# A change to a kernel

A Trainium2 kernel in Tile. Each change is traced through the code before it is run; then its result is given, and at the end why.

## The inputs

From the reference program:

~~~python
D_MODEL = 1024
BATCH = 1
SEQ = 1024
DEPTH = 1
DEC_BATCH = 8
DEC_SEQ = 1
PAST_LEN = 8192
PAGE_SIZE = 128
D_CONV = D_MODEL
CONV_A_W = 3
N_HEADS = 8
HEAD_K = 128
HEAD_V = 128
D_K = N_HEADS * HEAD_K
D_V = N_HEADS * HEAD_V
D_QKV = 2 * D_K + D_V
CONV_B_W = 4
CHUNK = 64
EPS = 1e-6
IN_SIZES = (D_CONV, D_CONV, D_CONV, D_CONV, D_QKV, D_V, N_HEADS, N_HEADS, D_MODEL, D_MODEL)
IN_COLS = sum(IN_SIZES)
kernel_name = "hybrid_shortconv_gdn_decode_step"
_drawn_inputs = setup_inputs
def setup_inputs(seed: int = 0) -> dict:
    key = jax.random.key(seed)
    ks = jax.random.split(key, 24)
    f32 = jnp.float32
    def nrm(k, shape, s):
        return jax.random.normal(k, shape, f32) * s
    dt = jnp.exp(jax.random.uniform(ks[14], (DEPTH, N_HEADS), f32, np.log(1e-3), np.log(1e-1)))
    dt_bias = dt + jnp.log(-jnp.expm1(-dt))
    return {
        "x_prompt": nrm(ks[0], (BATCH, SEQ, D_MODEL), 1.0),
        "x_sample": nrm(ks[1], (DEC_BATCH, DEC_SEQ, D_MODEL), 1.0),
        "c_prompt": nrm(ks[2], (BATCH, D_MODEL), 1.0),
        "c_sample": nrm(ks[3], (DEC_BATCH, D_MODEL), 1.0),
        "state_conv_a": nrm(ks[4], (DEPTH, DEC_BATCH, CONV_A_W - 1, D_CONV), 1.0),
        "state_conv_qkv": nrm(ks[5], (DEPTH, DEC_BATCH, CONV_B_W - 1, D_QKV), 1.0),
        "state_delta": nrm(ks[6], (DEPTH, DEC_BATCH, N_HEADS, HEAD_K, HEAD_V), 0.1),
        "ada_w": nrm(ks[7], (DEPTH, D_MODEL, 3 * D_MODEL), 0.5 * D_MODEL ** -0.5),
        "ada_b": nrm(ks[8], (DEPTH, 3 * D_MODEL), 0.01),
        "norm_pre": 1.0 + nrm(ks[9], (DEPTH, D_MODEL), 0.05),
        "w_in": nrm(ks[10], (DEPTH, D_MODEL, IN_COLS), D_MODEL ** -0.5),
        "conv_a_w": nrm(ks[11], (DEPTH, CONV_A_W, D_CONV), CONV_A_W ** -0.5),
        "conv_b_w": nrm(ks[12], (DEPTH, CONV_B_W, D_QKV), CONV_B_W ** -0.5),
        "a_log": jnp.log(jax.random.uniform(ks[13], (DEPTH, N_HEADS), f32, 1.0, 16.0)),
        "dt_bias": dt_bias,
        "onorm_w": 1.0 + nrm(ks[15], (DEPTH, HEAD_V), 0.05),
        "w_out_a": nrm(ks[16], (DEPTH, D_CONV, D_MODEL), D_CONV ** -0.5),
        "w_out_b": nrm(ks[17], (DEPTH, D_V, D_MODEL), D_V ** -0.5),
        "w_o": nrm(ks[18], (DEPTH, D_MODEL, D_MODEL), D_MODEL ** -0.5),
        "norm_post": 1.0 + nrm(ks[19], (DEPTH, D_MODEL), 0.05),
    }
def setup_inputs(seed=0):
    import zlib
    import numpy as np
    out = dict(_drawn_inputs(seed))
    spreads = {}
    factors = {'ada_b': 2.714, 'onorm_w': 6.181, 'norm_post': 3.626}
    for name, (base, spread) in spreads.items():
        noise = np.random.default_rng([zlib.crc32(name.encode()), seed]).standard_normal(out[name].shape)
        drawn = base * np.exp(spread * noise) if base else spread * noise
        out[name] = __import__('jax').numpy.asarray(drawn.astype(out[name].dtype))
    for name, factor in factors.items():
        out[name] = (out[name] * factor).astype(out[name].dtype)
    return out
~~~

## The kernel

This version passes the check below. Parts that the changes do not touch are left out, as marked.

~~~python
from contextlib import ExitStack
import concourse.bass as bass
import concourse.tile as tile
from concourse import mybir
from concourse.masks import make_identity
from concourse._compat import with_exitstack
F32 = mybir.dt.float32
F32R = mybir.dt.float32r
I32 = mybir.dt.int32
AF = mybir.ActivationFunctionType
ALU = mybir.AluOpType
PSUM = bass.MemoryType.PSUM
DRAM = bass.MemoryType.DRAM
P = 128
D = 1024
NK = 8
S = 1024
NB = 8
NT = S + NB
NH = 8
C = 128
NC = S // C
# ... lines 23 to 25 left out
CW = 3 + S + 4 * NB
CY = S + 4 * NB
UW = 2 + S + 3 * NB
UY = S + 3 * NB
# ... lines 30 to 36 stand in the diff
NSL, NSR = 22, 7
# ... lines 38 to 44 stand in the diff
X_LEAD = 4
X_NEXT = 8
# ... lines 47 to 54 left out
class Sched:
    def __init__(self):
        self.clk = dict.fromkeys(("V", "A", "PE", "GP", "SY", "DMA"), 0.0)
        self.cur = None
        self.chain = True
        self.table = None
        self.cold, self.run = True, 0.0
    def note(self, eng, cost, lat=0.0):
        if self.cur:
            ready = self.cur.t + (CROSS if self.cur.eng != eng else 0.0 if eng == "PE" else SAME)
        else:
            ready = self.clk["PE"] + CROSS if eng in "VA" else 0.0
        t = max(self.clk[eng], ready)
        if eng == "PE" and self.cold:
            if t > self.clk[eng] + 300.0:
                self.run = t
            if t < self.run + 3400.0:
                cost *= 2.0
        end = t + cost
        self.clk[eng] = end
        if self.cur and self.chain:
            self.cur.t, self.cur.eng = end + lat, eng
    def dma(self, eng, size):
        t = max(self.clk[eng], self.cur.t if self.cur else self.clk["PE"]) + 60.0
        self.clk[eng] = t
        self.clk["DMA"] = max(self.clk["DMA"], t + 1100.0) + size / 360.0
        self.arrival = self.clk["DMA"] + 700.0
        if self.cur and self.chain:
            self.cur.t, self.cur.eng = self.arrival, eng
    def at(self, t):
        self.cur.t, self.cur.eng = max(self.cur.t, t), None
    def loose(self, on=True):
        self.chain = not on
    def join(self, *engs):
        self.cur.t = max([self.cur.t] + [self.clk[e] for e in engs])
        self.cur.eng = None
class Strand:
    def __init__(self, gen, t):
        self.gen, self.t, self.slk, self.eng, self.pe, self.pri = gen, t, 0.0, None, 0, 5
class Paced:
    def __init__(self, eng, name, sched):
        self._e, self._n, self._s = eng, name, sched
    def __getattr__(self, op):
        f = getattr(self._e, op)
        n, s = self._n, self._s
        def call(*args, **kw):
            r = f(*args, **kw)
            out = kw.get("out", args[0] if args else None)
            size = 1
            for d in out.shape[1:]:
                size *= d
            if op == "dma_start":
                s.dma(n, 4 * size * out.shape[0])
            elif n == "PE":
                if op == "transpose":
                    s.note(n, max(size, out.shape[0]) * 2 / 2.4 + 2.0)
                elif kw["rhs"].dtype == F32:
                    s.note(n, 4 * max(size, kw["lhsT"].shape[-1]) / 2.4 + 4.0)
                else:
                    s.note(n, max(size, out.shape[0]) / 2.4 + 2.0)
            elif n == "V":
                if op in ("tensor_scalar", "tensor_copy"):
                    s.note(n, 100.0 + size / 1.92)
                else:
                    s.note(n, 66.0 + size / 0.96)
            elif n == "A":
                func = kw.get("func")
                if func in (AF.Exp, AF.Silu, AF.Sigmoid) and func != s.table:
                    s.table = func
                    s.clk["A"] += 1283.0
                s.note(n, 80.0 + size / 1.2)
            else:
                s.note(n, 100.0 + size / 1.2)
            return r
        return call
# ... lines 130 to 137 left out
):
    nc = tc.nc
    sched = Sched()
    V, A, PE, GP, SY = (Paced(e, n, sched) for e, n in (
        (nc.vector, "V"), (nc.scalar, "A"), (nc.tensor, "PE"), (nc.gpsimd, "GP"), (nc.sync, "SY")))
    cpool = ctx.enter_context(tc.tile_pool(name="const", bufs=1, side="left"))
    wpool = ctx.enter_context(tc.tile_pool(name="weights", bufs=2, side="left"))
    dram = ctx.enter_context(tc.tile_pool(name="scratch", bufs=1, space=DRAM))
# ... lines 146 to 150 left out
    def tt(out, a, b, op):
        V.tensor_tensor(out=out, in0=a, in1=b, op=op)
# ... lines 153 to 158 left out
        V.scalar_tensor_tensor(out=out, in0=a, scalar=s, in1=b, op0=op0, op1=op1)
    def store(out, in_):
        sched.loose()
        SY.dma_start(out=out, in_=in_)
        sched.loose(False)
    def act(out, in_, func, **kw):
        A.activation(out=out, in_=in_, func=func, **kw)
    def split(hi, lo, src):
        A.copy(out=hi, in_=src)
        tt(lo, src, hi.bitcast(F32), ALU.subtract)
# ... lines 169 to 172 left out
        for _ in range(3):
# ... lines 174 to 192 left out
    GP.affine_select(out=triu, in_=ones, pattern=[[1, P]], compare_op=ALU.is_ge, fill=0.0, base=0,
                     channel_multiplier=-1)
    m_strict = cpool.tile([P, P], F32, name="m_strict")
    GP.memset(m_strict, 0.0)
    GP.affine_select(out=m_strict, in_=m_strict, pattern=[[-1, P]], compare_op=ALU.is_gt, fill=BIG, base=0,
                     channel_multiplier=1)
    m_causal = cpool.tile([P, P], F32, name="m_causal")
    GP.memset(m_causal, 0.0)
    GP.affine_select(out=m_causal, in_=m_causal, pattern=[[1, P]], compare_op=ALU.is_ge, fill=-BIG, base=0,
                     channel_multiplier=-1)
# ... lines 203 to 214 left out
    gc = cpool.tile([P, NC, NH], F32, name="gc")
    neg = {}
# ... lines 217 to 220 left out
    qs_s = cpool.tile([P, NH, NB, 2], F32, name="qs_s")
# ... lines 222 to 224 left out
    gsc = dram.tile([NC * NH, C], F32, name="gsc")
    smp = dram.tile([2, NB, NH], F32, name="smp")
# ... lines 227 to 244 left out
    bg = []
    def startup(jobs):
        sp = tc.alloc_tile_pool(name="start", bufs=1, side="left")
# ... lines 248 to 261 left out
        SY.dma_start(out=cx[0:NB, :], in_=c_sample)
        SY.dma_start(out=cx[NB:9, :], in_=c_prompt)
        SY.dma_start(out=xs[8], in_=x_sample[:, 0, :])
        A.dma_start(out=rows[0:24, :], in_=ada_b[0].rearrange("(t p) -> t p", p=P))
        A.dma_start(out=rows[24:32, :], in_=norm_pre[0].rearrange("(t p) -> t p", p=P))
        A.dma_start(out=rows[32:128, :], in_=conv_b_w[0].rearrange("w (t p) -> (w t) p", p=P))
        A.dma_start(out=rows2[0:24, :], in_=conv_a_w[0].rearrange("w (t p) -> (w t) p", p=P))
        A.dma_start(out=rows2[24:25, :], in_=onorm_w)
        aw, due, done = {}, {}, {}
# ... lines 271 to 310 left out
        V.tensor_copy(out=cT[:, :, 0:9], in_=pt[:, 0:128].rearrange("p (k n) -> p k n", n=16)[:, :, 0:9])
        A.copy(out=cP[:, :, 0:9], in_=cT[:, :, 0:9])
# ... lines 313 to 316 left out
        V.tensor_copy(out=vecs, in_=pt[:, 0:P])
        V.tensor_copy(out=vecs2, in_=pt[:, P:P + 25])
# ... lines 319 to 474 left out
        def main_gen():
            for k in range(NK):
# ... lines 477 to 480 left out
                _, hi, lo = wq[0]
# ... lines 482 to 502 left out
        for gen, pe, pri in ((load_gen(), 0, 0), (mod_gen(), 1, 1), (tr_gen(), 1, 2), (x8_gen(), 0, 2), (norm_gen(), 0, 3),
                             (mdl_gen(), 0, 4), (split_gen(), 0, 6), (main_gen(), 1, 7), (hist_gen(), 0, 8)):
            bg.append(Strand(gen, 0.0))
            bg[-1].pe, bg[-1].pri = pe, pri
        while bg:
            e = min(bg, key=lambda e: (max(e.t, sched.clk["PE"] if e.pe else 0.0), e.pri))
            t0 = e.t
# ... lines 510 to 513 left out
        sched.cold = False
        return pb, acc
    def step(e):
        sched.cur = e
        sched.chain = True
        try:
            v = next(e.gen)
            e.slk = SLK if v is None else v
        except StopIteration:
            bg.remove(e)
        sched.cur = None
        sched.chain = True
# ... lines 526 to 529 left out
    def start(gen):
        bg.append(Strand(gen, sched.cur.t if sched.cur else sched.clk["PE"]))
# ... lines 532 to 535 left out
    def force(cond):
        n = 0
        while not cond():
            e = min(bg, key=lambda e: e.t)
            sched.clk["PE"] = max(sched.clk["PE"], e.t)
            for e in list(bg):
                if e.t <= sched.clk["PE"]:
                    t0 = e.t
                    step(e)
                    if e.t == t0:
                        e.t += 100.0
            n += 1
# ... lines 548 to 553 stand in the diff
            self.extend(pool, tag, n, width)
        def extend(self, pool, tag, n, width):
            self.free += [(pool, f"{tag}{i}", width) for i in range(n)]
        def ready(self, n=1):
            return len(self.free) >= n
        def take(self, name, w):
# ... lines 560 to 566 stand in the diff
            self.held[id(v)] = (i, v)
            return v
        def give(self, v):
            self.free.append(self.held.pop(id(v))[0])
# ... lines 571 to 575 left out
    def when(*conds):
        while not all(c() for c in conds):
            yield
    wq = {}
    def w_load(jobs, i):
# ... lines 581 to 587 stand in the diff
        if i >= len(jobs):
            return
        e, n = wq[i], jobs[i][2]
        if not lo:
            e[1] = wpool.tile([P, NK, P], F32R, tag="whi", name="whi", bufs=2)
# ... lines 593 to 598 left out
    def run(jobs, first, stop):
        for i in range(first, stop):
            w_ap, c0, n, src, before, evac, after = jobs[i]
# ... lines 602 to 605 left out
            _, hi, lo = wq.pop(i)
            rh, rl = src()
            for gi, (g0, gn) in enumerate(GROUPS):
                ps = ps_main()
                for k in range(NK):
                    if isinstance(rh, Rows):
                        force(lambda: k in rh.rows)
                    PE.matmul(ps[:n, :gn], lhsT=hi[:, k, :n], rhs=rh[:, k, g0:g0 + gn], start=k == 0, stop=False)
                    PE.matmul(ps[:n, :gn], lhsT=hi[:, k, :n], rhs=rl[:, k, g0:g0 + gn], start=False, stop=False)
                    PE.matmul(ps[:n, :gn], lhsT=lo[:, k, :n], rhs=rh[:, k, g0:g0 + gn], start=False,
                              stop=k == NK - 1)
                    if k < NK - 1:
                        slot()
                    if gi == 1 and k in (1, 4) and i + 1 < stop:
                        w_split(jobs, i + 1, k == 4)
                evac(gi, g0, gn, ps)
                if gi == 2 and after:
                    after()
                slot()
    def drain_bg():
        force(lambda: not bg)
    x_src = lambda: (xh, xl)
    jobs = []
    def ba_gen():
# ... lines 630 to 643 left out
        SY.dma_start(out=al, in_=a_log.to_broadcast([P, NH]))
        SY.dma_start(out=db, in_=dt_bias.to_broadcast([P, NH]))
# ... lines 646 to 649 left out
        sq = ap_.tile([P, 9, NH], F32, name="sq")
# ... lines 651 to 654 left out
        act(u, u, AF.Exp, scale=-1.0)
        ts(sq, u, 2.0, op0=ALU.add)
        V.reciprocal(out=sq, in_=sq)
# ... lines 658 to 672 left out
        V.tensor_copy(out=gcf, in_=pt[:, 0:64])
        neg["gc"] = ngc = ap_.tile([P, NC, NH], F32, name="ngc")
# ... lines 675 to 683 left out
        V.tensor_copy(out=gcr, in_=pt[:64, 0:C])
        SY.dma_start(out=gsc, in_=gcr)
        act(u[:NB, 0, :], xg[:NB, 8, :], AF.Exp)
        SY.dma_start(out=smp[0], in_=u[:NB, 0, :])
        SY.dma_start(out=smp[1], in_=beta[:NB, 8, :])
        SY.dma_start(out=gbs.rearrange("p a b h -> p (a b h)"),
                     in_=smp.rearrange("a b h -> (a b h)").unsqueeze(0).to_broadcast([P, 2 * NB * NH]))
        flags["ba"] = True
    flags = {}
    nraw = [0]
    smpl = lambda a: a[:, S + 3:S + 3 + 29:4]
    busy = [False, False]
    def qkv_job(c0, t, ready, dst, post):
        ri = nraw[0] % 2
        nraw[0] += 1
        def evac(gi, g0, gn, ps):
            raw = raws[ri]
            if gi == 0:
                force(lambda: not busy[ri])
            win = raw[:, 3 + S:CW].rearrange("p (b w) -> p b w", w=4)
            n = min(gn, S - g0)
            A.copy(out=raw[:, 3 + g0:3 + g0 + n], in_=ps[:, :n])
            if gi == 2:
                GP.tensor_copy(out=win[:, :, 0:3], in_=hist_q[:, t, :].rearrange("p (b w) -> p b w", w=3))
            if n < gn:
                A.copy(out=win[:, :, 3], in_=ps[:, n:gn])
                A.copy(out=last_q[:, t, :], in_=ps[:, n - 3:gn])
        def after():
            busy[ri] = True
            start(gen())
        def gen():
            while not ready():
                yield
            d, raw = dst(), raws[ri]
            act(d, raw[:, 0:CY], AF.Copy, scale=tap_b(t, 0))
            yield 0.0
            for w in range(1, 4):
                for a, b in CHV:
                    stt(d[:, a:b], raw[:, w + a:w + b], tap_b(t, w), d[:, a:b], ALU.mult, ALU.add)
                yield 0.0
            busy[ri] = False
# ... lines 725 to 743 stand in the diff
        tt(DB, DA, wide(m_strict), ALU.max)
        yield
        tt(DA, DA, wide(m_causal), ALU.min)
# ... lines 747 to 768 stand in the diff
                    c = half * 4 + i
                    transpose(pt[:, i * C:(i + 1) * C], kq[:, src, c * C:(c + 1) * C])
                sched.loose()
                for i in range(4):
                    c = half * 4 + i
                    act(junk(), pt[:, i * C:(i + 1) * C], AF.Square, accum_out=sq[:, c:c + 1])
                if src == 0:
                    tt(kd[:, half * 4:half * 4 + 4, :], pt.rearrange("p (c d) -> p c d", d=C),
# ... lines 777 to 784 stand in the diff
        nx = bp.tile([P, NC], F32, tag="nx", name="nx", bufs=2)
        vs = bp.tile([P, NC], F32, tag="vs", name="vs", bufs=2)
        bh = beta[:, 0:NC, h]
        tt(vs, rk, bh, ALU.mult)
        stt(cB, vs, -1.0, rk, ALU.mult, ALU.mult)
# ... lines 790 to 798 stand in the diff
            yield
            for c2 in (2 * half, 2 * half + 1):
                pt = ps_aux().rearrange("p (c n) -> p c n", c=2)
                for i in range(2):
                    cs = slice((2 * c2 + i) * C - half * 512, (2 * c2 + i + 1) * C - half * 512)
                    for j, (l_, r_) in enumerate(((kh, kh), (kh, kl), (kl, kh))):
                        PE.matmul(pt[:, i, :], lhsT=l_[:, 0, cs], rhs=r_[:, :, cs], start=j == 0, stop=j == 2)
                sched.loose()
                for i in range(2):
                    c = 2 * c2 + i
# ... lines 809 to 816 stand in the diff
        for b in range(4):
# ... lines 818 to 828 stand in the diff
        for g in range(4):
# ... lines 830 to 836 stand in the diff
                c = half * 4 + i
                transpose(pt[:, i * C:(i + 1) * C], vT[:, c * C:(c + 1) * C])
            sched.loose()
            tt(vp[:, half * 4:half * 4 + 4, :], pt.rearrange("p (c d) -> p c d", d=C),
# ... lines 841 to 850 stand in the diff
        yield 0.0
        for j in range(31, 0, -1):
# ... lines 853 to 855 left out
            tt(tv, Tw[:, r0:8, j:j + 1].to_broadcast([P, n, j]),
               At[:, j:j + 1, 0:j].to_broadcast([P, n, j]), ALU.mult)
# ... lines 858 to 874 stand in the diff
            A.copy(out=U[bs, :, bs], in_=Un[bs])
        for b in range(2):
            bs = slice(32 * b, 32 * b + 32)
            A.copy(out=T11[bs, :, bs], in_=Tn[bs])
# ... lines 879 to 887 left out
        for p in (0, 1):
# ... lines 889 to 900 left out
            sched.loose()
            A.copy(out=U[b1, :, b2], in_=pt[b1, :, 0:32])
            A.copy(out=T11[b2, :, 0:32], in_=pt2[b2, :, 0:32])
            yield 0.0
        pt = ps_aux().rearrange("p (c j) -> p c j", j=64)
# ... lines 906 to 922 stand in the diff
            cs = slice(c * C, (c + 1) * C)
            if c == 0:
                X = vp[:, 0, :]
# ... lines 926 to 943 left out
            Sn = bp.tile([P, C], F32, tag="S", name="S", bufs=2)
# ... lines 945 to 949 left out
            sched.loose()
            A.copy(out=on[:, c, :], in_=po[:, 0:C])
# ... lines 952 to 957 stand in the diff
        stt(so, so, 1.0 / C, ssq, ALU.mult, ALU.add)
        ro = rsqrt(bp, so, P, NC, "ro", "o")
        yield
        tt(on, on, ro.unsqueeze(2).to_broadcast([P, NC, C]), ALU.mult)
# ... lines 962 to 964 left out
        sz = st["sz"]
        yb = on_
        for half in range(2):
            pt = ps_aux()
            for i in range(4):
                transpose(pt[:, i * C:(i + 1) * C], on[:, half * 4 + i, :])
            hs = slice(half * 512, (half + 1) * 512)
            sched.loose()
            stt(yb[:, hs], pt, onorm, sz[:, hs], ALU.mult, ALU.mult)
            yield
# ... lines 975 to 987 stand in the diff
            st["v"] = d
            start(delta_gen(h, st))
        qkv_job(COL_V + h * P, 16 + h, lambda: "q" in st and T4.ready(), lambda: T4.get("vT", CY), vpost)
        return st
# ... lines 992 to 1002 stand in the diff
        st = {}
        def after():
            store(sc[t], st["g"])
            T4.give(st["g"])
        def evac(gi, g0, gn, ps):
            if gi == 0:
                st["g"] = T4.take("gate", NT)
            A.copy(out=st["g"][:, g0:g0 + gn], in_=ps[:, :gn])
        jobs.append((w_in, col + t * P, P, x_src, None, evac, after))
    def branch_a_jobs(t):
        st = {}
# ... lines 1014 to 1030 left out
        def conv():
# ... lines 1032 to 1055 left out
        def z_after():
            tt(st["h"], st["h"], st["z"], ALU.mult)
            store(yAsc[t], st["h"])
            T4.give(st["z"])
            T4.give(st["h"])
        for col, ev, af in ((COL_H, h_evac, None), (COL_C, c_evac, c_after), (COL_B, b_evac, None),
# ... lines 1062 to 1075 stand in the diff
        tt(prod[:, 1], qq, qq, ALU.mult)
        tt(prod[:, 2], kk, qq, ALU.mult)
# ... lines 1078 to 1083 left out
        V.tensor_copy(out=qk, in_=pt[:, 2 * NB:3 * NB])
# ... lines 1085 to 1088 left out
        ks, fk, fq, egs = sm("ks"), sm("fk"), sm("fq"), sm("egs")
        tt(ks, kk, rk_, ALU.mult)
        tt(fk, rk_, eg_, ALU.mult)
        tt(fq, rq_, eg_, ALU.mult)
        tt(qk, qk, rk_, ALU.mult)
# ... lines 1094 to 1114 stand in the diff
        tt(r, v_s[:, h, :], r, ALU.subtract)
        tt(r, r, be_, ALU.mult)
        tt(o_, pqv[:, :, 1], fq, ALU.mult)
# ... lines 1118 to 1120 left out
        sched.cur.t += 4000.0
        yield
        pt = ps_aux()
        transpose(pt[:NB, 0:P], r)
# ... lines 1125 to 1132 stand in the diff
        for b in range(NB):
            act(rB[:, b, :], rB[:, b, :], AF.Copy, scale=ks[:, b:b + 1])
            stt(s0[:, b, :], s0[:, b, :], egs[:, b:b + 1], rB[:, b, :], ALU.mult, ALU.add)
            if b % 2:
                yield
        store(n_delta_s[0, :, h].rearrange("b d e -> d b e"), s0)
        T4.give(s0_)
# ... lines 1140 to 1146 stand in the diff
        t_ = bp.tile([P, W], F32, name="sn_t")
# ... lines 1148 to 1156 left out
    def conv_state_gen(branch):
# ... lines 1158 to 1163 left out
        for src, n, nt, o_p, o_s, row in (which,):
            for t0 in range(0, nt, 4):
# ... lines 1166 to 1170 left out
                lq = T4.get("lq", 512)
# ... lines 1172 to 1177 left out
    def rowgate_gen():
        pt = [ps_aux(), ps_aux()]
        for k in range(NK):
            yield from when(lambda: T4.ready(3))
            raw, hi, lo = (T4.get(n_, D) for n_ in ("rg_r", "rg_h", "rg_l"))
# ... lines 1183 to 1197 left out
        SY.dma_start(out=ab, in_=ada_b[:, 2 * D:3 * D].to_broadcast([9, D]))
        SY.dma_start(out=npw, in_=norm_post[:, 0:D].to_broadcast([9, D]))
# ... lines 1200 to 1211 left out
        flags["rg"] = True
    def side_gen():
        yield from conv_state_gen("a")
        yield from rowgate_gen()
    def hook(i, f):
# ... lines 1217 to 1231 stand in the diff
        branch_a_jobs(t)
    hook(iga, lambda: (start(sample_gen(NH - 1)), start(sample_norm_gen()), start(conv_state_gen("b"))))
# ... lines 1234 to 1237 left out
    def alloc(key, side):
        pools[key] = tc.alloc_tile_pool(name=key, bufs=1, side=side)
# ... lines 1240 to 1242 left out
        for key in list(range(SG, NK)) + ["B"]:
# ... lines 1244 to 1255 left out
    def weight_gen(raw):
        sums = {}
        for n, (key, p, g) in enumerate(UNITS):
            a11, a12, a21, a22 = ((key, o, hf, g) for o in range(2) for hf in range(2))
            src = {"P1": a11, "P2": a12, "P6": a11, "P7": a21, "P4": a22, "P5": None, "P3": a12}[p]
# ... lines 1261 to 1263 left out
            hi, lo = (v.rearrange("p k c -> p (k c)") for v in (hi_, lo_))
            v = raw[src] if src else sums.pop(g)
            A.copy(out=hi, in_=v)
            yield
            tt(lo, v, hi.bitcast(F32), ALU.subtract)
            made[key, p, g] = (hi_, lo_)
# ... lines 1270 to 1276 stand in the diff
                tt(raw[a21], raw[a11], raw[a21], ALU.subtract)
                tt(raw[a11], s_, raw[a11], ALU.subtract)
# ... lines 1279 to 1282 left out
    def park_gen():
        for k in range(4):
# ... lines 1285 to 1296 left out
            for r, v in enumerate((a, b)):
                yield from when(lambda: T4.ready(2))
                hi, lo = T4.get("phi", NT), T4.get("plo", NT)
# ... lines 1300 to 1311 left out
    def yblock_gen():
        lo_half, hi_half = slice(0, HT), slice(HT, NT)
        pairs = lambda v: v.rearrange("p (k n) -> p k n", k=2)
        for p in PROD:
            yield from when(lambda: len(yblk) < 3)
            yblk[p] = parts = []
            for kk in (0, 2):
                if p in ("P1", "P2", "P3"):
                    yield from when(lambda: T4.ready(3))
                    raw, hi, lo = (T4.get(n_, NT) for n_ in ("yraw", "thi", "tlo"))
# ... lines 1322 to 1329 left out
                else:
                    yield from when(lambda: T4.ready(2), lambda: parked)
                    hi, lo = T4.get("thi", NT), T4.get("tlo", NT)
# ... lines 1333 to 1338 left out
    def block_gen():
        part = lambda v, k: v[:, (k % 2) * HT:(k % 2) * HT + HT]
        fa, fb, t1, out = {}, {}, {}, {b: [] for b in ("T2", "T3", "T4")}
        def halves(b, k, v):
# ... lines 1343 to 1345 left out
            hi, lo = (part(v_, k).bitcast(F32R) for v_ in out[b][-1])
# ... lines 1347 to 1369 left out
        for b, src in (("T3", fa), ("T4", fb)):
# ... lines 1371 to 1395 left out
        act(h, c, AF.Copy, scale=tap_a(t, 2))
        V.tensor_copy(out=last_a[:, t, 0:2], in_=c[:, S - 2:S])
        V.tensor_copy(out=last_a[:, t, 2:10], in_=c[:, S:NT])
# ... lines 1399 to 1458 left out
        SY.dma_start(out=sg, in_=gBsc[t])
# ... lines 1460 to 1467 left out
    def products_b():
# ... lines 1469 to 1472 left out
        for p in PROD:
# ... lines 1474 to 1501 left out
            for hl in yblk.pop(p):
                for v in hl:
# ... lines 1504 to 1509 stand in the diff
        for g in (weight_load(raw), weight_gen(raw), block_gen()):
# ... lines 1511 to 1516 left out
    def load_rows(key, ysc):
        for k in range(NK):
            yield from when(lambda: T4.ready(3))
            raw, hi, lo = (T4.get(n_, NT) for n_ in ("yraw", "yhi", "ylo"))
# ... lines 1521 to 1529 left out
    rows, held = {"ya": {}}, {"ya": []}
# ... lines 1531 to 1534 left out
        SY.dma_start(out=dst, in_=src)
# ... lines 1536 to 1541 left out
    def wo_gen():
        for t in range(NK):
            yield from when(lambda: T4.ready(3 if flags.get("rg") else 6))
            raw, lo, hi = (T4.get(n_, D) for n_ in ("wor", "wol", "woh"))
# ... lines 1546 to 1554 left out
    for t in range(NK):
        st = {}
# ... lines 1557 to 1559 left out
        def oa_evac(gi, g0, gn, ps, t=t, st=st):
# ... lines 1561 to 1568 left out
        jobs.append((w_out_a, t * P, P, lambda: [Rows(rows["ya"], i) for i in range(2)], oa_before, oa_evac,
                     (lambda: drop_rows("ya")) if t == NK - 1 else None))
    hook(ioa, lambda: start(side_gen()))
    hook(ioa + 1, lambda: start(wo_gen()))
# ... lines 1573 to 1588 stand in the diff
    pb.release()
    psum["pa"] = tc.alloc_tile_pool(name="pa", bufs=4, space=PSUM)
    psum["pm"] = tc.alloc_tile_pool(name="pm", bufs=4, space=PSUM)
# ... lines 1592 to 1595 left out
    A.copy(out=wbh[:, :, 0:16], in_=wba)
    tt(wbh[:, :, 32:48], wba, wbh[:, :, 0:16].bitcast(F32), ALU.subtract)
    ba_ = T4.get("ba", NT)
    ba = ba_[:48]
# ... lines 1600 to 1607 left out
        A.copy(out=ba[:, g0:g0 + gn], in_=ps[:48, :gn])
# ... lines 1609 to 1618 left out
    SY.dma_start(out=gtp, in_=gatesc[NB:9, :].to_broadcast([P, D]))
    SY.dma_start(out=gts, in_=gatesc[0:NB, :])
# ... lines 1621 to 1626 left out
        SY.dma_start(out=xr[:n], in_=x_prompt[0, i * P:(i + 1) * P, :] if i < 8 else x_sample[:, 0, :])
# ... lines 1628 to 1639 left out
        i, n, xr, mh, ml, held = pre.pop(j)
# ... lines 1641 to 1646 left out
        for half in range(2):
# ... lines 1648 to 1673 left out
        for half in range(2):
# ... lines 1675 to 1693 left out
def kernel(**inputs):
# ... lines 1695 to 1699 left out
    for name in _INS:
        a = _np.ascontiguousarray(inputs[name])
        arrays[f"in_{name}_dram"] = a
        args.append(nc.dram_tensor(f"in_{name}_dram", a.shape, mybir.dt.from_np(a.dtype), kind="ExternalInput").ap())
    for i, shape in enumerate(_OUTS):
        args.append(nc.dram_tensor(f"out_{i}_dram", shape, F32, kind="ExternalOutput").ap())
# ... lines 1706 to 1709 left out
~~~

## The check

Each version is built for the chip and then run in the instruction-level simulator with its race detector on. The run must end, and the outputs must be finite and agree with the reference within bounds. A version can fail by a data race, a semaphore race, a deadlock, NaN or inf, wrong values, a read of memory that it has not written, or a refusal by the build. The simulator fills memory that was never written with NaN and refuses most reads of bytes that still belong to an earlier tile. Tile gives a tile its slot at its first write; tiles of one tag take their slots in the order in which the code first writes them, while other ready work may be reordered; a deadlock over slots is found when the kernel is built.

## Change 1, to the kernel above

~~~diff
--- before.py
+++ after.py
@@ -30,7 +30,8 @@
 COL_H, COL_C, COL_B, COL_Z, COL_Q, COL_K, COL_V = 0, 1024, 2048, 3072, 4096, 5120, 6144
 COL_ZB, COL_BA, COL_GA, COL_GB = 7168, 8192, 8208, 9232
 BIG = 1.0e30
-NT4 = 6
+NT4 = 7
+NHB = 11
 DYN = 2048
 HT = NT // 2
 PW = HT // 2
@@ -38,7 +39,9 @@
 SAME = 130.0
 CROSS = 60.0
 SLK = 450.0
-SG = 3
+SG = 0
+DEC = "qs"
+FILL = (1, 1, 1, 1, 1, 1, 1, 1)
 NAW = 8
 NAH = 3
 FG = (4, 1, 1, 1)
@@ -548,6 +551,7 @@
             assert n < 100000, "a strand never ends"
     def flag(*key):
         return lambda: flags.get(key)
+    LATE = ("gate", "lq")
     class Slots:
         def __init__(self, pool, tag, n, width):
             self.free, self.held = [], {}
@@ -560,7 +564,7 @@
             force(lambda: any(i[2] >= w for i in self.free))
             return self.get(name, w)
         def get(self, name, w):
-            i = min((i for i in self.free if i[2] >= w), key=lambda i: i[2])
+            i = min((i for i in self.free if i[2] >= w), key=lambda i: (i[2], ("hb" in i[1]) == (name in LATE)))
             self.free.remove(i)
             t = i[0].tile([P, i[2]], F32, tag=i[1], name=name)
             v = t[:, :w]
@@ -581,7 +585,7 @@
         if i >= len(jobs):
             return
         w_ap, c0, n = jobs[i][0:3]
-        raw = wpool.tile([P, NK, P], F32, tag="wraw", name="wraw", bufs=3)
+        raw = wpool.tile([P, NK, P], F32, tag="wraw", name="wraw", bufs=2)
         SY.dma_start(out=raw[:, :, :n], in_=w_ap[0, :, c0:c0 + n].rearrange("(k p) c -> p k c", p=P))
         wq[i] = [raw, None, None]
     def w_split(jobs, i, lo):
@@ -725,19 +729,16 @@
             act(d, d, AF.Silu)
             post(d)
         jobs.append((w_in, c0, P, x_src, None, evac, after))
+    gc_rows = lambda h: gsc.rearrange("(c h) i -> h c i", h=NH)[h].unsqueeze(0).to_broadcast([P, NC, C])
+    waiting = set()
     def decay_gen(h, st):
-        while not flags.get("ba") or (h and not flags.get(("qd", h - 1))) \
-                or (h > 1 and not flags.get(("inv", h - 2))):
-            yield
-        gcB = bp.tile([P, NC, C], F32, tag="gcB", name="gcB")
-        SY.dma_start(out=gcB, in_=gsc.rearrange("(c h) i -> h c i", h=NH)[h].unsqueeze(0).to_broadcast([P, NC, C]))
-        yield
-        while h > 1 and not flags.get(("done", h - 2)):
-            yield
-        DB = bp.tile([P, NC, C], F32, tag="DB", name="DB", bufs=2)
-        DA = bp.tile([P, NC, C], F32, tag="DA", name="DA", bufs=2)
+        yield from when(lambda: flags.get("ba") and (not h or flags.get((DEC, h - 1))), lambda: T4.ready(2))
+        DB_, DA_ = (T4.get(n_, S) for n_ in ("DB", "DA"))
+        DB, DA = (v.rearrange("p (c i) -> p c i", i=C) for v in (DB_, DA_))
+        SY.dma_start(out=DA, in_=gc_rows(h))
+        yield
         for c in range(NC):
-            act(DA[:, c, :], gcB[:, c, :], AF.Identity, bias=neg["gc"][:, c, h:h + 1])
+            act(DA[:, c, :], DA[:, c, :], AF.Identity, bias=neg["gc"][:, c, h:h + 1])
             if c % 4 == 3:
                 yield
         wide = lambda m: m.unsqueeze(1).to_broadcast([P, NC, C])
@@ -747,22 +748,32 @@
         yield
         act(DB, DB, AF.Exp, scale=-1.0)
         act(DA, DA, AF.Exp)
+        st.update(DB=DB, DA=DA, DB_=DB_, DA_=DA_)
+    def qd_gen(h, qd, gcB, t):
+        sched.at(t)
+        yield
         act(gcB, gcB, AF.Exp)
-        st.update(gcB=gcB, DB=DB, DA=DA)
+        yield
+        tt(qd, qd, gcB, ALU.mult)
+        T4.give(gcB)
+        flags[("qd", h)] = True
     junk = lambda: bp.tile([P, C], F32, tag="junk", name="junk", bufs=1)
     def delta_gen(h, st):
         ch = lambda a: a[:, :, h:h + 1]
-        while "DA" not in st or "v" not in st or (h > 1 and not flags.get(("done", h - 2))):
-            yield
-        kq, vT, gcB, DB, DA = st["kq"], st["v"], st["gcB"], st["DB"], st["DA"]
+        yield from when(lambda: "DA" in st)
+        waiting.add(h)
+        yield from when(lambda: T4.ready(4))
+        waiting.discard(h)
+        kq, vT, DB, DA = st["kq"], st["v"], st["DB"], st["DA"]
         V.tensor_copy(out=qs_s[:, h, :, 0], in_=smpl(kq[:, 0, :]))
         V.tensor_copy(out=qs_s[:, h, :, 1], in_=smpl(kq[:, 1, :]))
         V.tensor_copy(out=v_s[:, h, :], in_=smpl(vT))
         flags[("qs", h)] = True
-        kd = bp.tile([P, NC, C], F32, tag="kd", name="kd", bufs=2)
+        kd_, vp_, kh_, kl_ = (T4.get(n_, S) for n_ in ("kd", "vp", "kqh", "kql"))
+        kd, vp = (v.rearrange("p (c d) -> p c d", d=C) for v in (kd_, vp_))
         ssk = bp.tile([P, NC], F32, tag="ssk", name="ssk", bufs=2)
         ssq = bp.tile([P, NC], F32, tag="ssq", name="ssq", bufs=3)
-        for src, sq in ((0, ssk), (1, ssq)):
+        def sums(src, sq):
             for half in range(2):
                 pt = ps_aux()
                 for i in range(4):
@@ -777,8 +788,8 @@
                        ch(ekd)[:, half * 4:half * 4 + 4, :].to_broadcast([P, 4, C]), ALU.mult)
                 yield
             sched.join("A")
-            if src == 0:
-                yield 0.0
+        yield from sums(0, ssk)
+        yield 0.0
         ts(ssk, ssk, EPS, op0=ALU.add)
         rk = rsqrt(bp, ssk, P, NC, "rk")
         cB = bp.tile([P, NC], F32, tag="cB", name="cB", bufs=2)
@@ -790,9 +801,10 @@
         tt(nx, cB, egc[:, :, h], ALU.mult)
         yield
         for half in range(2):
-            while not T4.ready(2):
-                yield
-            kh_, kl_ = T4.get("kqh", S), T4.get("kql", S)
+            if half:
+                T4.give(kh_)
+                T4.give(kl_)
+                kh_, kl_ = T4.get("kqh", S), T4.get("kql", S)
             kh, kl = (v.bitcast(F32R).rearrange("p (s i) -> p s i", s=2) for v in (kh_, kl_))
             ks = kq[:, :, half * 512:half * 512 + 512]
             split(kh, kl, ks)
@@ -809,8 +821,9 @@
                     stt(DB[:, c, :], pt[:, i, 0:C], cB[:, c:c + 1], DB[:, c, :], ALU.mult, ALU.mult)
                 tt(DA[:, 2 * c2:2 * c2 + 2, :], pt[:, :, C:2 * C], DA[:, 2 * c2:2 * c2 + 2, :], ALU.mult)
                 yield
-            T4.give(kh_)
-            T4.give(kl_)
+        T4.give(kh_)
+        T4.give(kl_)
+        At_, Ts_ = T4.get("At", S), T4.get("Ts", S)
         sched.join("V")
         yield 0.0
         t_kk = sched.cur.t
@@ -818,11 +831,9 @@
             sched.loose(b < 3)
             bs = slice(32 * b, 32 * b + 32)
             SY.dma_start(out=sA[h, :, b].rearrange("c r j -> r c j"), in_=DB[bs, :, bs])
-        while not T4.ready():
-            yield
-        At_ = T4.get("At", S)
         At = At_.rearrange("p (r j) -> p r j", j=32)
-        Tw = bp.tile([P, 8, 32], F32, tag="Tw", name="Tw")
+        Tw, Tn, Un = (Ts_[:, o:o + 256].rearrange("p (r j) -> p r j", j=32) for o in (0, 512, 768))
+        Qs = Ts_[:, 0:512].rearrange("p (c j) -> p c j", j=64)
         tmp = bp.tile([P, 80], F32, tag="Ttmp", name="Ttmp")
         GP.tensor_copy(out=Tw, in_=Ti)
         sched.cur.t = t_kk
@@ -830,7 +841,6 @@
             sched.loose(g < 3)
             SY.dma_start(out=At[32 * g:32 * g + 32], in_=sA[h].rearrange("c b r j -> (c b) r j"))
         t_at, sched.cur.t = sched.cur.t, t_kk
-        vp = bp.tile([P, NC, C], F32, tag="vp", name="vp", bufs=2)
         for half in range(2):
             pt = ps_aux()
             for i in range(4):
@@ -841,10 +851,13 @@
                vs[:, half * 4:half * 4 + 4].unsqueeze(2).to_broadcast([P, 4, C]), ALU.mult)
             yield
         T4.give(vT)
-        qd = kq[:, 1, 0:S]
-        tt(qd, qd, gcB.rearrange("p c i -> p (c i)"), ALU.mult)
-        flags[("qd", h)] = True
-        yield
+        gcB = T4.get("gcB", S)
+        sched.loose()
+        SY.dma_start(out=gcB.rearrange("p (c i) -> p c i", i=C), in_=gc_rows(h))
+        t_gc = sched.arrival
+        sched.loose(False)
+        yield from sums(1, ssq)
+        start(qd_gen(h, kq[:, 1, 0:S], gcB, t_gc))
         ts(ssq, ssq, EPS, EPS * C, ALU.add, ALU.mult)
         yield
         sched.cur.t = max(sched.cur.t, t_at)
@@ -858,17 +871,17 @@
             tt(Tw[:, r0:8, 0:j], Tw[:, r0:8, 0:j], tv, ALU.add)
             yield 0.0
         T4.give(At_)
+        U_ = T4.get("U", S)
+        U = U_.rearrange("p (c j) -> p c j", j=C)
+        sched.loose()
+        for b in range(1, 4):
+            GP.memset(U[32 * b:32 * b + 32, :, 0:32 * b], 0.0)
         for g in range(4):
             sched.loose(g < 3)
             SY.dma_start(out=sT[h, :, :, g::4, :].rearrange("c b r j -> (c b) r j"), in_=Tw[32 * g:32 * g + 32])
-        Tn = bp.tile([P, NC, 32], F32, tag="Tn", name="Tn")
-        Un = bp.tile([P, NC, 32], F32, tag="Un", name="Un")
         SY.dma_start(out=Tn, in_=sT[h].rearrange("c b r j -> (b r) c j"))
         yield
-        while h and not flags.get(("done", h - 1)):
-            yield
         V.transpose(out=Un.rearrange("p c j -> p (c j)"), in_=Tn.rearrange("p c j -> p (c j)"))
-        Qs = bp.tile([P, NC, 64], F32, tag="Qs", name="Qs")
         sched.loose()
         for b in range(4):
             bs = slice(32 * b, 32 * b + 32)
@@ -906,17 +919,17 @@
         for c in range(NC):
             PE.matmul(pt[0:64, c, :], lhsT=DB[64:128, c, 0:64], rhs=U[64:128, c, 64:128], start=True, stop=True)
         A.copy(out=Qs[0:64], in_=pt[0:64])
-        flags[("inv", h)] = True
+        T4.give(st["DB_"])
         yield
         pt = ps_aux().rearrange("p (c j) -> p c j", j=64)
         for c in range(NC):
             PE.matmul(pt[0:64, c, :], lhsT=T11[:, c, :], rhs=Qs[0:64, c, :], start=True, stop=True)
         A.copy(out=U[0:64, :, 64:128], in_=pt[0:64])
-        yield
-        while (h > 1 and not flags.get(("out", h - 2))) or not T4.ready():
-            yield
-        on_ = T4.get("on", S)
-        on = on_.rearrange("p (c d) -> p c d", d=C)
+        T4.give(Ts_)
+        flags[("inv", h)] = True
+        yield
+        on_, on = st["DA_"], DA
+        yield from when(lambda: flags.get(("qd", h)))
         so = bp.tile([P, NC], F32, tag="so", name="so", bufs=2)
         Sp = None
         for c in range(NC):
@@ -952,6 +965,8 @@
             act(junk(), po[:, 0:C], AF.Square, accum_out=so[:, c:c + 1])
             yield
         store(n_delta_p[0, 0, h], Sp)
+        for v in (kd_, vp_, U_):
+            T4.give(v)
         flags[("done", h)] = True
         sched.join("A")
         yield 0.0
@@ -975,13 +990,14 @@
         sched.join("V")
         store(yBsc[h, :, 0:S], yb)
         T4.give(on_)
+        T4.give(sz)
         flags[("out", h)] = True
     def head_jobs(h):
         st = {}
         def kdst():
-            st["kq"] = bp.tile([P, 2, CY], F32, tag="kq", name="kq", bufs=2)
+            st["kq"] = bp.tile([P, 2, CY], F32, tag="kq", name="kq", bufs=3)
             return st["kq"][:, 0, :]
-        qkv_job(COL_K + h * P, 8 + h, lambda: h < 2 or flags.get(("done", h - 2)), kdst,
+        qkv_job(COL_K + h * P, 8 + h, lambda: h < 3 or flags.get(("done", h - 3)), kdst,
                 lambda d: start(decay_gen(h, st)))
         qkv_job(COL_Q + h * P, h, lambda: "kq" in st, lambda: st["kq"][:, 1, :], lambda d: st.update(q=True))
         def vpost(d):
@@ -992,11 +1008,11 @@
     def zb_job(h, st):
         def z_evac(gi, g0, gn, ps):
             if gi == 0:
-                force(lambda: h < 2 or flags.get(("out", h - 2)))
-                st["szt"] = bp.tile([P, NT], F32, tag="sz", name="sz", bufs=2)
+                st["szt"] = T4.take("sz", NT)
             act(st["szt"][:, g0:g0 + gn], ps[:, :gn], AF.Silu)
         def z_after():
             V.tensor_copy(out=z_s[:, h, :], in_=st["szt"][:, S:NT])
+            flags["z", h] = True
             st["sz"] = st["szt"]
         jobs.append((w_in, COL_ZB + h * P, P, x_src, None, z_evac, z_after))
     def gate_job(col, t, sc):
@@ -1062,14 +1078,12 @@
                             (COL_Z, z_evac, z_after)):
             jobs.append((w_in, col + t * P, P, x_src, None, ev, af))
     def sample_gen(h):
-        while not flags.get(("qs", h)) or (h and not flags.get(("smp", h - 1))) or not T4.ready(3):
+        while not flags.get(("qs", h)) or (h and not flags.get(("smp", h - 1))) or not T4.ready(2 + 4 * len(waiting)):
             yield
         sm = lambda name, w=NB: bp.tile([P, w], F32, tag=f"sm_{name}", name=f"sm_{name}")
-        s0_, sh_, sl_ = (T4.get(n_, S) for n_ in ("S0", "S0h", "S0l"))
+        s0_, rB_ = T4.get("S0", S), T4.get("rB", S)
         s0 = s0_.rearrange("p (b e) -> p b e", e=C)
         SY.dma_start(out=s0, in_=state_delta[0, :, h].rearrange("b d e -> d b e"))
-        qr = bp.tile([P, NB, 4], F32R, tag="sm_qr", name="sm_qr")
-        split(qr[:, :, 0:2], qr[:, :, 2:4], qs_s[:, h])
         kk, qq = qs_s[:, h, :, 0], qs_s[:, h, :, 1]
         prod = sm("prod", 3 * NB).rearrange("p (a b) -> p a b", b=NB)
         tt(prod[:, 0], kk, kk, ALU.mult)
@@ -1094,21 +1108,12 @@
         tt(qk, qk, rq_, ALU.mult)
         V.tensor_copy(out=egs, in_=eg_)
         yield
-        hi, lo = (v.bitcast(F32R).rearrange("p (b e) -> p b e", e=C) for v in (sh_, sl_))
-        split(hi, lo, s0)
-        yield
         pq = ps_aux()
         for b in range(NB):
-            PE.matmul(pq[:, 4 * b:4 * b + 4], lhsT=hi[:, b, :], rhs=qr[:, b, :], start=True, stop=False)
-            PE.matmul(pq[:, 4 * b:4 * b + 2], lhsT=lo[:, b, :], rhs=qr[:, b, 0:2], start=False, stop=True)
+            PE.matmul(pq[:, 2 * b:2 * b + 2], lhsT=s0[:, b, :], rhs=qs_s[:, h, b, :], start=True, stop=True)
             if b % 4 == 3:
                 yield
-        T4.give(sh_)
-        T4.give(sl_)
-        pqr = pq[:, 0:4 * NB].rearrange("p (n t) -> p n t", t=4)
-        pqv = sm("pq", 2 * NB).rearrange("p (n t) -> p n t", t=2)
-        V.tensor_copy(out=pqv, in_=pqr[:, :, 2:4])
-        tt(pqv, pqr[:, :, 0:2], pqv, ALU.add)
+        pqv = pq[:, 0:2 * NB].rearrange("p (n t) -> p n t", t=2)
         r, t_ = sm("r"), sm("t")
         o_ = os_all[:, h, :]
         tt(r, pqv[:, :, 0], fk, ALU.mult)
@@ -1125,8 +1130,6 @@
         rT = bp.tile([NB, P], F32, tag="sm_rT", name="sm_rT")
         V.tensor_copy(out=rT, in_=pt[:NB, 0:P])
         SY.dma_start(out=rsc[h], in_=rT)
-        yield from when(lambda: T4.ready())
-        rB_ = T4.get("rB", S)
         rB = rB_.rearrange("p (b e) -> p b e", e=C)
         SY.dma_start(out=rB, in_=rsc[h].unsqueeze(0).to_broadcast([P, NB, C]))
         yield
@@ -1140,7 +1143,7 @@
         T4.give(rB_)
         flags["smp", h] = True
     def sample_norm_gen():
-        while not flags.get(("smp", NH - 1)):
+        while not flags.get(("smp", NH - 1)) or not flags.get(("z", NH - 1)):
             yield
         W = NH * NB
         osf = os_all.rearrange("p h b -> p (h b)")
@@ -1217,15 +1220,21 @@
         w_ap, c0, n, src, before, evac, after = jobs[i]
         jobs[i] = (w_ap, c0, n, src, (lambda: (before() if before else None, f())), evac, after)
     gates = [(COL_GB, t, gBsc) for t in range(NK)] + [(COL_GA, t, gAsc) for t in range(NK)]
+    stz = []
     for h in range(NH):
         i0 = len(jobs)
-        st_h = head_jobs(h)
+        stz.append(head_jobs(h))
         if h:
             hook(i0, lambda h=h: start(sample_gen(h - 1)))
-        for g in gates[2 * h:2 * h + 2]:
-            gate_job(*g)
-        zb_job(h, st_h)
+        for _ in range(FILL[h]):
+            gate_job(*gates.pop(0))
+        if h:
+            zb_job(h - 1, stz[h - 1])
     iga = len(jobs)
+    for n, g in enumerate(gates):
+        gate_job(*g)
+        if n == 1:
+            zb_job(NH - 1, stz[NH - 1])
     pools = {}
     T = {}
     for t in range(SG):
@@ -1270,7 +1279,7 @@
             yield
             if p == "P2":
                 yield from when(lambda: a22 in raw and a21 in raw)
-                s_ = wpool.tile([P, NK, P], F32, tag="wraw", name="wsum", bufs=3)
+                s_ = wpool.tile([P, NK, P], F32, tag="wraw", name="wsum", bufs=2)
                 s_ = sums[g] = s_.rearrange("p k c -> p (k c)")
                 tt(s_, raw[a21], raw[a22], ALU.add)
                 yield
@@ -1504,6 +1513,7 @@
                     T4.give(v)
     def to_products():
         drain_bg()
+        T4.free = [i for i in T4.free if i[0] is not bp]
         bp.release()
         T4.extend(alloc("m", "left"), "sl", NSL, NT)
         raw = {}
@@ -1573,16 +1583,15 @@
     pb, acc = startup(jobs)
     T4 = Slots(alloc("t4", "left"), "t4", NT4, CY)
     bp = tc.alloc_tile_pool(name="bpool", bufs=1, side="left")
+    T4.extend(bp, "hb", NHB, CY)
     raws = [bp.tile([P, CW], F32, name=f"raw{i}") for i in range(2)]
     for r_ in raws:
         GP.memset(r_[:, 0:3], 0.0)
-    U = bp.tile([P, NC, C], F32, name="U")
     T11 = bp.tile([64, NC, 64], F32, name="T11")
     Ti = bp.tile([P, 8, 32], F32, name="Ti")
     GP.memset(Ti, 0.0)
     for g in range(4):
         GP.memset(Ti.rearrange("p r j -> p (r j)")[32 * g:32 * g + 32, g:g + 253:36], 1.0)
-    GP.memset(U, 0.0)
     GP.memset(T11, 0.0)
     for gi, (g0, gn) in enumerate(GROUPS):
         jobs[0][5](gi, g0, gn, acc[gi])
~~~

### Trace

1. Inventory, in diff order.
- Constants: NT4 7, NHB 11, SG 0, DEC, FILL.
- Slots: new preference key on "hb" tags.
- `wraw` bufs 3 to 2, and the same for `wsum`.
- decay_gen: DA and DB come from T4, and the gc rows load straight into DA.
- New qd_gen with its own gcB.
- delta_gen: waits changed; kd, vp, kh/kl, At, Ts (Tw/Qs/Tn/Un), U and gcB come from T4; `sums` is split; `on` reuses DA.
- kq bufs 3; sz from T4.
- sample_gen: fp32 matmul into `pq[:, 2b:2b+2]`, rB taken early.
- sample_norm waits for "z".
- Job order, removal of bp slots from T4, removal of the persistent U.

2. Slot choice. The key is `(i[2], ("hb" in i[1]) == (name in LATE))`. All 18 slots have width CY = 1056. For "gate", an hb slot gives True and a t4 slot gives False, so t4 wins; for "kd" the reverse holds. It is only a preference. Slots of NT, S and D all fit.

3. SBUF growth in bytes per partition. Removed: gcB 4096, DB/DA/kd/vp pairs 32768, U 4096, Tw/Tn/Un 3072, Qs 2048, sz pair 8256, one wraw 4096, sm_qr 128, sm_pq 64, in all 58624. Added: 12 slots of 4224 = 50688 and one kq of 8448, in all 59136. Net is about 512 bytes. With SG = 0, three `branch_a_jobs` calls also leave this phase. The full total is left out, so no overflow can be claimed.

4. Does one head ever get a slot from an empty list? It waits for `ready(4)`, then takes kd, vp, kh, kl. At half 1 it gives two and takes two. It then gives two and takes At and Ts. `T4.give(vT)` precedes gcB, and `T4.give(At_)` precedes U. No yield stands between any give and its get, so `min` always has a candidate.

5. Can the strands starve? A head holds DA, DB and vT while it waits for four. The next decay needs `flags.get((DEC, h - 1))`, set only after head h-1 has its four, so only one head can be parked with DA and DB. An earlier head waiting late holds DA only, since kd, vp and U are given at "done". Adding two vT, two or three sz and a gate leaves at least four of 18. Sample strands hold two, need no more, and yield to waiters through `2 + 4 * len(waiting)`. `T4.take("sz", NT)` forces strands until a slot is free. No cycle.

6. decay_gen values. DMA puts gc rows in DA, then `act(DA[:, c, :], DA[:, c, :], AF.Identity, bias=...)` works in place per chunk, elementwise. DB is formed from DA by max before DA is clipped by min. The same numbers result.

7. Is the exponential applied to q before its norm is taken? `yield from sums(1, ssq)` finishes its four transposes per half before `start(qd_gen(...))`. The splits of kq were traced earlier still. qs_s reads columns from S+3, outside `kq[:, 1, 0:S]`. The chunk loop waits on `flags.get(("qd", h))`, set after the multiply. That closes it. The old local `qd` is no longer assigned; whether the left-out chunk lines name it cannot be seen.

8. U now lands on recycled bytes. Are all blocks written? Memsets: rows 32-63 cols 0-31, rows 64-95 cols 0-63, rows 96-127 cols 0-95. Diagonals come from Un. For p = 0 and 1 the adjacent block `U[b1, :, b2]` fills rows 0-31 cols 32-63 and rows 64-95 cols 96-127. `A.copy(out=U[0:64, :, 64:128], ...)` fills the rest. Coverage is complete. The read `U[64:128, c, 64:128]` finds rows 96-127 cols 64-95 zeroed by b = 3. The old U held stale upper blocks after head 0, so no correct code leaned on zeros there.

9. Ts layout: Tw 0-255, Qs 0-511, Tn 512-767, Un 768-1023. Qs overlaps Tw only, and Tw's last printed readers are the four sT stores, traced before any printed Qs write; Tile tracks the overlap. The transpose reads 512-767 and writes 768-1023, disjoint. Ts is given after the matmul reading Qs.

10. `on` over DA: chunk c writes `on[:, c, :]` from `po`, the bytes of DA's chunk c only. The matmuls feeding po stand before that copy, though lines 926-949 are partly left out; chunks c+1 onward are untouched. DB is given after its last printed use. `T4.give(on_)` passes the same object as `st["DA_"]`, so the id lookup holds.

11. Removed waits include done h-1 before the transpose and done h-2 before delta. T11 is still one tile. Could head h write T11 before head h-1 has read it? No printed line waits for "inv" now. The strands are spaced, however: decay h cannot begin until delta h-1 has its slots, then runs a DMA, eight activations, two masks and two exponentials, roughly 8-10 us. Normally v of head h also comes five jobs, about 50 us, after v of h-1. Once started, delta has no slot wait before its T11 read. The T11 window is three product stages plus the last matmul, a few microseconds. Overlap looks unlikely, but only modelled time prevents it.

12. Pairs such as nx, vs and S with bufs=2 lose the done h-2 guard. kq's `done h-3` bounds live heads to three. If head h reaches nx while h-2 is looping, its first write waits for a release by h-2. Nothing h-2 needs comes from head h's data, and ready work may be reordered, so no printed dependence closes a cycle.

13. sample_gen: lhsT `s0[:, b, :]` is [128,128] fp32 and rhs [128,2] fp32, output two columns, legal. Each matmul is a complete group in its own columns, so clearing the bank's bits harms no accumulation, as the Trainium skill says under PSUM. `tt(r, pqv[:, :, 0], fk)` and `tt(o_, pqv[:, :, 1], fq)` have one PSUM input each, within the VectorE limit on that page.

14. z ordering: zb_job(h-1) follows head h; the last is among the gates. sample_norm waits for ("z", 7), and `flags["z", h]` is that key. Whether the norm tail waits for `st["sz"]` is in left-out lines 962-964. FILL uses 8 gates and the rest follow iga, 16 in all.

15. wraw at 2: the look-ahead in run is left out. A third load would merely wait for the split of the first, which does not depend on it. wsum also fits unless two sums and a load are mutually needed, which no printed line shows.

16. to_products drains, drops free bp slots, then releases bp. Every slot that a printed strand takes before this is returned by the end of the drain, so no hb slot survives.

17. Weighing: the riskiest new access is T11 shared between heads without a flag, closed only by the qs/decay spacing; the riskiest recycled bytes are U, closed by the memsets with the block copies. No certain fault was found, so a pass is forecast.

Verdict before the run: it passes the check (chance of passing: 74 in 100).

### Result

The version deadlocked.

~~~text
DeadlockException: Deadlock detected!
Tile S0_3298 (needed by I-3300, InstDMACopy from kernel.py::104) is waiting for a slot of tag 'hb5' of pool 'bpool' (bufs=1); all of that tag's slots are held by kd_1195.
Tile DA_3653 (needed by I-3654, InstDMACopy from kernel.py::104) is waiting for a slot of tag 'hb4' of pool 'bpool' (bufs=1); all of that tag's slots are held by sz_1840.
Tile sm_egs_4127 (needed by I-4133, InstTensorCopy from kernel.py::104) is waiting for a slot of tag 'sm_egs' (without tag= or offset=, a tile's tag is its name) of pool 'bpool' (bufs=1); all of that tag's slots are held by sm_egs_3386.
Tile S0_4046 (needed by I-4048, InstDMACopy from kernel.py::104) is waiting for a slot of tag 'hb2' of pool 'bpool' (bufs=1); all of that tag's slots are held by U_2881.
Tile Ts_3414 (needed by I-3474, InstTensorCopy from kernel.py::104) is waiting for a slot of tag 't43' of pool 't4' (bufs=1); all of that tag's slots are held by kql_3075.
Tile S0_5313 (needed by I-5315, InstDMACopy from kernel.py::104) is waiting for a slot of tag 'hb1' of pool 'bpool' (bufs=1); all of that tag's slots are held by kd_3072.
Tile gcB_3525 (needed by I-3526, InstDMACopy from kernel.py::104) is waiting for a slot of tag 't44' of pool 't4' (bufs=1); all of that tag's slots are held by kqh_3290.
Tile kql_3291 (needed by I-3293, InstTensorTensor from kernel.py::104) is waiting for a slot of tag 't45' of pool 't4' (bufs=1); all of that tag's slots are held by kqh_3074.
Tile S_3192 (needed by I-3193, InstTensorScalarPtr from kernel.py::104) is waiting for a slot of tag 'S' (without tag= or offset=, a tile's tag is its name) of pool 'bpool' (bufs=2); all of that tag's slots are held by S_3098, S_3181.
Tile kq_3305 (needed by I-3306, InstActivation from kernel.py::104) is waiting for a slot of tag 'kq' (without tag= or offset=, a tile's tag is its name) of pool 'bpool' (bufs=3); all of that tag's slots are held by kq_1360, kq_2131, kq_754.
[cut]
~~~

## Trying a fix

The tag `S` has `bufs=2`, and `S_3192` waits behind `S_3098` and `S_3181`. Each chunk writes a new `Sn` from the previous `Sp`, so one chunk loop needs both slots for the handover. Two loops traced in turn each keep one state, and neither can write its next. Deleting the wait for `done` of h-1 before `V.transpose` set this off; step 12 considered only h-2. The `kqh`, `kd`, `U` and `kq` lines are likely followers; the message is cut. A repair must keep chunk loops one at a time. Waiting at the loop keeps the inverse overlapped, which more `S` buffers would not order. The same deletion exposes shared `T11`, mended by waiting for `inv` of h-1. `nx`, also two deep, can now meet three live heads and gets a third.

~~~diff
--- before.py
+++ after.py
@@ -794,5 +794,5 @@
         rk = rsqrt(bp, ssk, P, NC, "rk")
         cB = bp.tile([P, NC], F32, tag="cB", name="cB", bufs=2)
-        nx = bp.tile([P, NC], F32, tag="nx", name="nx", bufs=2)
+        nx = bp.tile([P, NC], F32, tag="nx", name="nx", bufs=3)
         vs = bp.tile([P, NC], F32, tag="vs", name="vs", bufs=2)
         bh = beta[:, 0:NC, h]
@@ -882,4 +882,5 @@
         SY.dma_start(out=Tn, in_=sT[h].rearrange("c b r j -> (b r) c j"))
         yield
+        yield from when(lambda: not h or flags.get(("inv", h - 1)))
         V.transpose(out=Un.rearrange("p c j -> p (c j)"), in_=Tn.rearrange("p c j -> p (c j)"))
         sched.loose()
@@ -930,5 +931,5 @@
         yield
         on_, on = st["DA_"], DA
-        yield from when(lambda: flags.get(("qd", h)))
+        yield from when(lambda: flags.get(("qd", h)), lambda: not h or flags.get(("done", h - 1)))
         so = bp.tile([P, NC], F32, tag="so", name="so", bufs=2)
         Sp = None
~~~

With the loops ordered, at most two states are live, and every `S` waits only for work traced before it. A head parked at the loop holds `DA`, `kd`, `vp` and `U` and asks for no further slot, so the T4 count has no cycle; the `inv` wait points to an earlier head only. `nx` adds 32 bytes. Remaining risks are small tags or PSUM orders in left-out lines and a second fault behind the cut message. Chance of passing: 73 in 100.

The patched version passed the check.

The run confirms the patch as a whole; it was not run on a chip. It cures the fault, giving up overlap between chunk loops. "must keep chunk loops one at a time" is too strong: with two loops, a third `S` slot would also let either advance. That `Sn` is computed from `Sp` was guessed at left-out lines. No run tested the `inv` wait or third `nx` alone; the `inv` wait could stand later, before the first `T11` write.

## Why change 1 failed

A wait for a slot needs no data dependence: a tile of a tag waits for the last use of the tile whose slot it takes. The order closes a circle when that use is part of the waiting write itself, or is traced later behind another wait for the same tag, and no other slot of the tag can come free. If each `Sn` is computed from `Sp`, both held states here are of these kinds: one is read by the waiting write, the other by the other head's next write. This follows from the slot order stated with the check. Before the change, the `done` wait on head h-1 kept the carried states of two heads apart.

On a chip. The build stops while the instructions are being ordered, so no program exists and nothing reaches a chip.

The trace in hindsight. The forecast was wrong. Step 12 had the right tag. It named "nx, vs and S with bufs=2" but tested only head h against h-2, and closed with "Nothing h-2 needs comes from head h's data". Slot waits need no data dependence. Step 11 listed the removed `done` h-1 wait but tested it for `T11` only. The printed `Sn` line with `bufs=2`, the kept `Sp` and the new `qd`-only wait, taken together over two adjacent heads, would have pointed to the cycle.

Step 5 was incomplete. "Holds DA only" is true of a head past `done`, but `T4.give(v)` for `kd_, vp_, U_` stands after the loop. A head in the loop therefore holds DA, kd, vp and U. The step counted only the slots that `T4` hands out, so its "No cycle" did not cover `S` and the other tags that `bp.tile` takes directly.

Step 11's worry about `T11` was sound, and modelled time is no guard. The patched version orders those writes behind `inv` of head h-1. No reported run shows a fault there.

To carry over. When a change removes a wait that kept two strands from being in a loop at once, count the slots each trip holds while taking the next from the same tag. With bufs=2 and a carried tile, one interleaved allocation from the other strand can close a cycle even without a data dependence.
